# A change to a kernel

A Trainium2 kernel in raw Bass. Each change is traced through the code before it is run; then its result is given, and at the end why.

## The inputs

From the reference program:

~~~python
D_MODEL = 1024
BATCH = 1
SEQ = 512
DEPTH = 1
DEC_BATCH = 8
DEC_SEQ = 4
PAST_LEN = 4096
PAGE_SIZE = 128
GLA_HEADS = 4
GLA_DK = D_MODEL // 16
GLA_DV = D_MODEL // 8
GLA_QK = GLA_HEADS * GLA_DK
GLA_V = GLA_HEADS * GLA_DV
GLA_RANK = 16
GLA_TAU = 16.0
GLA_CHUNK = 64
M_HEADS = 4
M_DH = D_MODEL // 8
M_WIDTH = M_HEADS * M_DH
M_CHUNK = 64
CONV_W = 4
FORGET_BIAS = 3.0
R_WIDTH = D_MODEL // 2
R_BLOCKS = 8
R_BS = R_WIDTH // R_BLOCKS
R_C = 8.0
D_FF = 2816
FFN_CONV_W = 3
N_BRANCH = 3
EPS = 1e-6
IN_SIZES = (GLA_QK, GLA_QK, GLA_V, GLA_V, GLA_RANK,
            M_WIDTH, M_HEADS, M_HEADS, M_WIDTH,
            R_WIDTH, R_WIDTH,
            N_BRANCH * D_MODEL)
D_IN = sum(IN_SIZES)
D_BRANCH = GLA_V + M_WIDTH + R_WIDTH
kernel_name = 'hybrid_gla_mlstm_rglru_convffn_step'
~~~

The reference program's inputs, by name, type and shape:

~~~text
x_prompt: float32 [1, 512, 1024]
x_sample: float32 [8, 4, 1024]
state_gla_S: float32 [1, 8, 4, 64, 128]
state_mlstm_C: float32 [1, 8, 4, 128, 128]
state_mlstm_n: float32 [1, 8, 4, 128]
state_mlstm_m: float32 [1, 8, 4]
state_mlstm_conv: float32 [1, 8, 3, 512]
state_rglru_h: float32 [1, 8, 512]
state_rglru_conv: float32 [1, 8, 3, 512]
state_ffn_conv: float32 [1, 8, 2, 5632]
norm_mix_g: float32 [1, 1024]
w_in: float32 [1, 1024, 6680]
b_in: float32 [1, 6680]
w_gla_a2: float32 [1, 16, 256]
b_gla_a2: float32 [1, 256]
gla_norm_g: float32 [1, 512]
mlstm_conv_w: float32 [1, 4, 512]
mlstm_conv_b: float32 [1, 512]
w_mlstm_q: float32 [1, 4, 128, 128]
w_mlstm_k: float32 [1, 4, 128, 128]
w_mlstm_v: float32 [1, 4, 128, 128]
mlstm_norm_g: float32 [1, 512]
rglru_conv_w: float32 [1, 4, 512]
rglru_conv_b: float32 [1, 512]
w_rglru_r: float32 [1, 8, 64, 64]
b_rglru_r: float32 [1, 512]
w_rglru_i: float32 [1, 8, 64, 64]
b_rglru_i: float32 [1, 512]
rglru_lambda: float32 [1, 512]
w_branch: float32 [1, 1536, 1024]
w_out: float32 [1, 1024, 1024]
norm_ffn_g: float32 [1, 1024]
w_up: float32 [1, 1024, 5632]
ffn_conv_w: float32 [1, 3, 5632]
ffn_conv_b: float32 [1, 5632]
w_down: float32 [1, 2816, 1024]
norm_f_g: float32 [1024]
~~~

## The kernel

This version passes the check below. Parts that the changes do not touch are left out, as marked.

~~~python
from contextlib import ExitStack
import numpy as np
import concourse.bass as bass
from concourse import mybir
F32 = mybir.dt.float32
F32R = mybir.dt.float32r
ALU = mybir.AluOpType
ACT = mybir.ActivationFunctionType
X = mybir.AxisListType.X
P = 128
D_MODEL, SEQ, NB, LS = 1024, 512, 8, 4
TS = NB * LS
T = SEQ + TS
HT = T // 2
DK, DV, H = 64, 128, 4
# ... lines 16 to 18 left out
MCH = 128
NMC = SEQ // MCH
CW, FW = 4, 3
# ... lines 22 to 33 left out
PW = CW - 1 + SEQ
SW = CW - 1 + LS
PADM = PW + NB * SW
CONVM = PADM - (CW - 1)
# ... lines 38 to 50 left out
P_G2, P_GG, P_MG, P_MCW, P_MCB, P_RCW, P_RCB, P_BR, P_BI, P_LAM = 52, 60, 64, 68, 84, 88, 104, 108, 112, 116
P_FW, P_FB, P_A2 = 128, 128 + 3 * 2 * NF, 128 + 4 * 2 * NF
PAR_N = P_A2 + 2
# ... lines 54 to 64 left out
def layer(nc, io):
    ctx = ExitStack()
    with ctx:
        sems = {}
        def s(name):
            if name not in sems:
                sems[name] = ctx.enter_context(nc.semaphore("s_" + name))
            return sems[name]
        BASE = 16512
        def at(name, shape, off, dt=F32):
            return nc.alloc_sbuf_tensor_at(name, shape, dt, offset=BASE + off)
        def up32(n):
            return (n + 31) // 32 * 32
        TB = T * 4
        RXB = up32(4 * PADM * 4)
# ... lines 80 to 89 left out
        par = at("par", [P, PAR_N + KD], o + 1024)
# ... lines 91 to 95 left out
        kw = at("kw", [P, H, P], o)
        vt = at("vt", [P, H, P + 1], o + 2048)
        arg = at("arg", [P, H, P], o + 4128)
# ... lines 99 to 127 left out
        pm = at("pm", [P, 4, PADM], o)
        xs2 = at("xs2", [TS, D_MODEL], o)
        o += RXB
        w0 = o
        mcv = at("mcv", [P, H, T], o)
        mk = at("mk", [P, H, T], o + 4 * TB)
        mq = at("mq", [P, H, T], o + 8 * TB)
# ... lines 135 to 147 left out
        rt = [at(f"rt{i}", [P, PADM], w0 + 12288 + i * 2304) for i in range(6)]
# ... lines 149 to 164 left out
        sel = at("sel", [4, H, P], o + 2336)
        wa2 = at("wa2", [RANK, 2 * P], o + 4384)
        wq = at("wq", [P, 3, H, P], o + 5408)
        bd = at("bd", [P, 2, 4, P], o + 11552)
        ch = at("ch", [P, NB, P], o + 11552)
        cols = at("cols", [P, 5, 100], o + 15648)
        ecol = at("ecol", [P, 5, 68], o + 17664)
        rowb = at("rowb", [4, T], o + 19040)
# ... lines 173 to 179 left out
        ch_buf = [ch, at("ch1", [P, NB, P], w0 - RXB), at("ch2", [P, NB, P], w0 - RXB + 4096)]
# ... lines 181 to 184 left out
        mstat = sml[:, 116:126]
# ... lines 186 to 192 left out
        graw = at("graw", [KD, P], w0 + 24576)
        r64 = at("r64", [P, T], early + 4 * TB)
        h0raw = at("h0raw", [NB, 512], early + 5 * TB)
        nraw = at("nraw", [NB * H, P], early + 5 * TB + 2048)
        f0 = rest
        hh = at("hh", [P, NF, T], f0, F32R)
        hl = at("hl", [P, NF, T], f0 + NF * TB, F32R)
        fraw = at("fraw", [2 * NB, 2 * D_FF], w0)
        f1 = f0 + 2 * NF * TB
# ... lines 202 to 208 left out
        ssa = at("ssa", [P, T], f2 + 6016 + TB)
        fstat = at("fstat", [P, 10], f2 + 6016 + 2 * TB)
        assert BASE + f2 + 6016 + 2 * TB + 64 <= 229368
        fout = at("fout", [2 + 2 * NB, 2 * D_FF], 36864)
# ... lines 213 to 219 stand in the diff
        def halves(i):
            return pair(i).rearrange("p (a b) -> p a b", a=2)[:, :, 0:HT]
        def split(ap):
            return ap.rearrange("p (a b) -> p a b", a=2)
        def bank(i):
            return ps[:, i * 512:(i + 1) * 512]
        def sam(ap, width=SW):
# ... lines 227 to 233 stand in the diff
            return slice(CHUNK * k, CHUNK * (k + 1)) if k < NCH else slice(SEQ, T)
        def mcols(c):
            return slice(MCH * c, MCH * (c + 1)) if c < NMC else slice(SEQ, T)
        visits = {}
        def plan(u, part, *what):
            visits.setdefault((u, part), []).extend(what)
        plan(1, 0, ("a2", 0))
        plan(3, 0, ("decays", 0))
        plan(5, 0, ("rows", 0))
        plan(8, 0, ("gprep", 0))
        for k in range(NCH + 3):
            plan(10 + k, 0, ("gla", k))
        for h in range(H):
            plan(20 + h, 0, ("gd", h))
        plan(23, 0, ("csn", 0), ("rgc", 0))
        plan(24, 0, ("gfin", 0))
# ... lines 250 to 259 stand in the diff
            seq += [[("mA", c)], [("mB", c)], [("mC", c)]]
        seq += [[("mA", NMC)]]
        for h in range(H):
            seq += [[("sH", h)], [("sI", h)]]
        seq[-1].append(("sN", 0))
        seq += [[("mC", NMC)], [("mout", 0), ("mfin", 0)]]
        for slot, steps in zip(slots, seq):
            plan(*slot, *steps)
# ... lines 268 to 271 left out
        def _(sp):
# ... lines 273 to 314 left out
            for n, name in enumerate(("w_mlstm_q", "w_mlstm_k", "w_mlstm_v")):
                sp.dma_start(wq[:, n], io[name][0].rearrange("h d e -> d h e")).then_inc(s("wq_in"), 16)
# ... lines 317 to 324 left out
            for n in range(3):
                gates = tiles(w_in, C_GATE + GATE_OF[n] * D_MODEL, KD)
                rows_ = BRANCH_ROWS[n]
                outs = w_branch[rows_:rows_ + 512, :].rearrange("(k p) (m c) -> m p k c", p=P, c=P)
                u0 = U_GB + KD * n
                def pair_of_units(i):
                    for r in range(2):
# ... lines 332 to 334 left out
                        sp.dma_start(stage[:, slot, KT_IN:KT_GB], one(outs, i * 2 + r)).then_inc(s(f"branch{slot}"), 16)
# ... lines 336 to 369 left out
        def _(pool):
            done = [0]
            def then(ins):
                done[0] += 1
                ins.then_inc(s("pool_step"), 1)
                pool.wait_ge(s("pool_step"), done[0])
# ... lines 376 to 389 left out
            for t, v, fill in ((negs, 0.0, NEG), (caus, 1.0, 0.0)):
# ... lines 391 to 393 left out
                pick(view, ALU.is_ge, fill, 0, [[-LS, NB], [0, LS]], 1).then_inc(s("masks"), 1)
            then(pool.memset(blk[:], 1.0))
            then(pick(blk[:], ALU.is_ge, 0.0, 0, [[-LS, NB]], 1))
            pick(blk[:], ALU.is_ge, 0.0, LS - 1, [[LS, NB]], -1).then_inc(s("masks"), 1)
            then(pool.memset(blkc[:], 0.0))
            pick(blkc[:].rearrange("p a (b t) -> p a b t", t=LS), ALU.not_equal, 1.0, 0,
                 [[1, NB], [-1, NB], [0, LS]], 0).then_inc(s("masks"), 1)
            then(pool.memset(sel[:], 0.0))
            pick(sel[:], ALU.not_equal, 1.0, 0, [[-1, H], [0, P]], 1).then_inc(s("masks"), 1)
# ... lines 403 to 409 left out
        def _(pe):
            mm = nc.tensor.matmul
            def tr(out, in_, k):
                return nc.tensor.transpose(out, in_, ident[0:k, 0:k])
# ... lines 414 to 423 left out
            def unit(u, slot, dst, hi, lo):
                pe.wait_ge(s("lo"), u + 1)
                gemm(halves(dst), slot, 0, KT_IN, x_of(hi), x_of(lo)).then_inc(s("gemm"), 1)
            def start():
                pe.wait_ge(s("ident"), 1)
                pe.wait_ge(s("gain_in"), 16)
                tr(bank(7)[:, 0:KD], graw[:], KD).then_inc(s("par_tr"), 1)
# ... lines 431 to 451 left out
                tr(bank(4)[:, P + n1:PAR_N], praw[0:n2, 2, :], n2).then_inc(s("par_tr"), 1)
# ... lines 453 to 458 left out
                tr(bank(5)[:, 224:256], nraw[0:NB * H, :], NB * H).then_inc(s("par_tr"), 1)
            def v_a2(_):
                pe.wait_ge(s("evac"), 1)
                pe.wait_ge(s("wa2_m0_in"), 32)
                pe.wait_ge(s("par"), 2)
# ... lines 464 to 477 left out
            def v_gla(k):
# ... lines 479 to 486 left out
                if 1 <= k <= NCH + 1:
                    c = k - 1
                    n = CHUNK if c < NCH else TS
                    cs = prompt_cols(c)
# ... lines 491 to 507 left out
                if k <= NCH:
                    n = CHUNK if k < NCH else TS
                    cs = prompt_cols(k)
                    if k == 0:
                        pe.wait_ge(s("ke"), 1)
                        pe.wait_ge(s("evac"), U_MU)
                        pe.wait_ge(s("cols"), 1)
                        pe.wait_ge(s("ecol"), 1)
# ... lines 516 to 543 left out
            def v_cs(w):
# ... lines 545 to 549 left out
            def v_rg(i):
# ... lines 551 to 557 left out
                if i == 2:
                    pe.wait_ge(s("state_rows"), 2)
                for w in range(2):
                    for r in range(2):
                        n = CONVM // 2
                        ins = mm(bank(4 + 2 * w + r)[:, 0:n], bd[:, w, i, :], rt[i % 2][:, r * n:(r + 1) * n],
                                 start=True, stop=True)
                ins.then_inc(s("rg_mm"), 1)
            def v_rh(_):
                pe.wait_ge(s("or"), 4)
                pe.wait_ge(s("rg_copied"), 4)
# ... lines 569 to 586 stand in the diff
                if c == 0:
                    pe.wait_ge(s("mq"), H)
                    pe.wait_ge(s("mk"), H)
                else:
# ... lines 591 to 608 stand in the diff
                if c:
                    pe.wait_ge(s("mC"), c)
                else:
                    pe.wait_ge(s("ct0"), 1)
                for h in range(H):
                    ins = mm(bank(6 + h // 2)[:, (h % 2) * 129:(h % 2) * 129 + 129], mq[:, h, mcols(c)], ct[:, h, :],
                             start=True, stop=True)
                ins.then_inc(s("mB"), 1)
            def v_mC(c):
                n = MCH if c < NMC else TS
                pe.wait_ge(s("num"), c + 1)
                if c < NMC:
                    for h in range(H):
                        ins = mm(bank(4 + h // 2)[:, (h % 2) * 129:(h % 2) * 129 + 129], kw[:, h, :], vt[:, h, :],
                                 start=True, stop=True)
                    ins.then_inc(s("mU"), 1)
                pe.wait_ge(s("hn"), c + 1)
                for h in range(H):
                    ins = tr(bank(6)[:, h * P:h * P + n], ti[0:n, h, 0:P], n)
                ins.then_inc(s("m3"), 1)
# ... lines 629 to 635 stand in the diff
                for b in range(NB):
                    ins = tr(ps[:, 2048 + b * P:2048 + (b + 1) * P], ch_buf[h % 3][:, b, :], P)
                ins.then_inc(s("ch_tr"), 1)
            def v_sI(h):
# ... lines 640 to 643 left out
                for b in range(NB):
                    mm(bank(6)[0:TS, 0:129], qbm[:, b, :], cts[:, b, :], start=b == 0, stop=b == NB - 1)
                mm(bank(7)[0:TS, 0:129], pt[0:TS, h, 0:TS], vt[0:TS, h, :], start=True, stop=True)
                mm(bank(7)[:, 256:256 + NB], kw[0:TS, h, :], blk[:], start=True, stop=True)
                for g in range(2):
                    ins = mm(bank(4 + g), vt[0:TS, h, 0:P], kwb[:, 4 * g:4 * g + 4, :], start=True, stop=True)
                ins.then_inc(s("sI"), 1)
            def v_mout(_):
                pe.wait_ge(s("ch_new"), H)
                pe.wait_ge(s("m3_copied"), NMC + 1)
                for h in range(H):
                    tr(bank(4)[:, h * P:(h + 1) * P], ct[:, h, 0:P], P)
                tr(bank(5)[0:H, 0:P], ct[:, :, P], P)
                tr(bank(5)[0:NB * H, P:2 * P], nt, P).then_inc(s("state_tr"), 1)
# ... lines 658 to 664 stand in the diff
                    parts[what](k)
            def gb_unit(n, slot, hi, lo, u, between):
                pe.wait_ge(s("lo"), u + 1)
                if not isinstance(n, int) or n:
                    pe.wait_ge(s("gate_ev"), n)
                gemm(halves(0), slot, 0, KT_IN, x_of(xh), x_of(xl)).then_inc(s("gate_mm"), 1)
# ... lines 671 to 673 left out
                gemm(halves(1), slot, KT_IN, 4, x_of(hi), x_of(lo)).then_inc(s("gemm"), 1)
# ... lines 675 to 696 left out
            pe.wait_ge(s("state_rows"), 5)
            for j in range(KD):
# ... lines 699 to 702 left out
                tr(pair(2 + j % 2)[:, SEQ:T], xs2[:, j * P:(j + 1) * P], TS).then_inc(s("xt_tr"), 1)
# ... lines 704 to 766 left out
        def _(act):
            func = nc.scalar.activation
            done = [0]
            def then(ins):
                done[0] += 1
                ins.then_inc(s("act_step"), 1)
                act.wait_ge(s("act_step"), done[0])
            eps, one = cst[:, 0:1], cst[:, 1:2]
            outs = [0]
# ... lines 776 to 778 left out
            def hi(u):
# ... lines 780 to 787 left out
                func(whi[:, slot, 0:kt], stage[:, slot, 0:kt], ACT.Copy).then_inc(s("hi"), 1)
            def hi_at(k, u0, kt):
# ... lines 790 to 794 left out
                func(whi[:, slot, 0:kt], stage[:, slot, 0:kt], ACT.Copy).then_inc(s("hi"), 1)
            for t in range(4):
                act.dma_start(xtok[:, t, :], io["x_prompt"][0, t * P:(t + 1) * P, :]).then_inc(s(f"tokens{t}"), 16)
            act.dma_start(xtok[0:TS, 4, :], io["x_sample"].rearrange("b t d -> (b t) d")).then_inc(s("tokens4"), 16)
            act.wait_ge(s("cleared"), 2)
            func(cst[:, 3:4], one, ACT.Sqrt)
            for t in range(5):
# ... lines 802 to 811 stand in the diff
                func(xh[:, j, :], pair(j % 4)[:, 0:T], ACT.Copy, scale=par[:, P_G1 + j:P_G1 + j + 1]).then_inc(s("xh"), 1)
            def to_padded(dst, src, bias):
                func(dst[:, CW - 1:CW - 1 + HT], src[:, 0, :], ACT.Identity, bias=bias)
                func(dst[:, CW - 1 + HT:PW], src[:, 1, 0:SEQ - HT], ACT.Identity, bias=bias)
                return func(sam(dst[:, PW:PADM])[:, :, CW - 1:SW], src[:, 1, SEQ - HT:HT].rearrange("p (b t) -> p b t", t=LS),
                            ACT.Identity, bias=bias)
            def evac(u):
                src = halves(u % 2)
                act.wait_ge(s("gemm"), u + 1)
                if u == U_SMALL:
                    act.wait_ge(s("bsmall_in"), 48)
                    act.wait_ge(s("xl"), KD)
                    func(split(ga[:]), src[0:RANK], ACT.Identity, bias=cst[0:RANK, 2:3])
                    func(split(rowi[:]), src[32:32 + H], ACT.Identity, bias=cst[32:32 + H, 2:3])
                    ins = func(split(rowf[:, 0:T]), src[64:64 + H], ACT.Identity, bias=cst[64:64 + H, 2:3])
                elif u < U_MU:
                    i = u - U_QKV
                    if i == 0:
                        act.wait_ge(s("par"), 2)
# ... lines 831 to 852 left out
            def v_a2(_):
                act.wait_ge(s("a2"), 1)
                for j in range(2):
                    func(split(g1[:, j, :]), a2v[:, j], ACT.Abs, bias=par[:, P_A2 + j:P_A2 + j + 1]).then_inc(s("g_abs"), 1)
# ... lines 857 to 860 left out
                func(lz, lz, ACT.Exp, scale=-1.0).then_inc(s("lam"), 1)
                then(func(ra[:, 0:T], ra[:, 0:T], ACT.Exp, scale=-1.0))
                func(g1[:], g1[:], ACT.Ln, bias=one).then_inc(s("g_ln"), 1)
                func(ra[:, 0:T], ra[:, 0:T], ACT.Ln, bias=one[0:4]).then_inc(s("row_ln"), 1)
            def v_decays(_):
                act.wait_ge(s("bc"), 2)
                func(g1[:], bc[:], ACT.Exp, scale=1.0 / 16).then_inc(s("decays"), 1)
                func(kd[:], bc[:], ACT.Exp, scale=-1.0 / 16).then_inc(s("decays"), 1)
            def v_rows(_):
                act.wait_ge(s("cols"), 1)
                func(dcb, bank(5)[:, P:P + 48], ACT.Exp)
                func(ecol[:, 0:4, :], cols[:, 0:4, 32:100], ACT.Exp)
                func(ecol[0:TS, 4, :], cols[0:TS, 4, 32:100], ACT.Exp).then_inc(s("ecol"), 1)
                store(io["p_mlstm_m"].rearrange("l b h -> h (l b)"), rm[:, SEQ:SEQ + 1])
                store(io["s_mlstm_m"].rearrange("l b h -> h (l b)"), rm[:, SEQ + 5:SEQ + 5 * NB + 1:5])
            def v_gprep(_):
                act.wait_ge(s("out"), outs[0])
# ... lines 878 to 881 left out
                func(g1[:], g1[:], ACT.Exp, scale=1.0 / 16).then_inc(s("ee"), 1)
# ... lines 883 to 886 left out
            def v_gla(k):
                if k >= 2:
# ... lines 889 to 891 left out
                    func(gv[:, :, prompt_cols(c)], bank(7)[:, 0:H * CHUNK].rearrange("p (h t) -> p h t", h=H)[:, :, 0:n],
                         ACT.Copy).then_inc(s("t3_copied"), 1)
                if 1 <= k <= NCH + 1:
# ... lines 895 to 899 left out
                    func(ot[0:n], bank(6)[0:n].rearrange("p (h d) -> p h d", h=H), ACT.Copy).then_inc(s("ot"), 1)
                if k <= NCH:
# ... lines 902 to 905 left out
                    func(ket[0:n], bank(5)[0:n, 0:2 * P].rearrange("p (j d) -> p j d", j=2), ACT.Copy).then_inc(s("ket"), 1)
                    func(gvt[0:n], bank(4)[0:n].rearrange("p (h d) -> p h d", h=H), ACT.Copy).then_inc(s("gvt"), 1)
                if 1 <= k <= NCH + 1:
# ... lines 909 to 911 left out
                    func(grs[0:n], gsum[0:n], ACT.Sqrt, bias=eps[0:n], scale=1.0 / DV).then_inc(s("grs"), 1)
# ... lines 913 to 916 left out
            def v_cs(w):
                act.wait_ge(s("state_tr"), w + 1)
                r = rout[w]
                func(r[:], bank(4 + w)[0:27], ACT.Copy).then_inc(s("state_rows"), 1)
                act.wait_ge(s("state_rows"), w + 1)
# ... lines 922 to 924 left out
            def v_gfin(_):
                act.wait_ge(s("out"), outs[0])
                act.nop().then_inc(s("stored"), 1)
# ... lines 928 to 930 left out
            def v_rg(i):
# ... lines 932 to 934 left out
                c0 = CONVM // 2
                v = [pair(2 + w).rearrange("p (a b) -> p a b", a=2)[:, :, 0:c0] for w in range(2)]
                func(rt[2][:, 0:CONVM].rearrange("p (a b) -> p a b", a=2), v[0], ACT.Sigmoid, bias=par[:, P_BR + i:P_BR + i + 1])
                func(rt[3][:, 0:CONVM].rearrange("p (a b) -> p a b", a=2), v[1], ACT.Sigmoid, bias=par[:, P_BI + i:P_BI + i + 1])\
# ... lines 939 to 941 left out
                then(func(rt[2][:, 0:CONVM], rt[2][:, 0:CONVM], ACT.Tanh, scale=c4[:, i:i + 1]))
                func(rt[4][:, 0:CONVM], rt[2][:, 0:CONVM], ACT.Sqrt).then_inc(s("rg_u"), 1)
            def v_rh(_):
                act.wait_ge(s("out"), outs[0])
                act.wait_ge(s("state_tr"), 3)
                func(hrow[:], bank(4)[0:9], ACT.Copy).then_inc(s("state_rows"), 1)
# ... lines 948 to 981 stand in the diff
            def v_mB(c):
                rms_of(c, MCH)
            def v_mC(c):
                n = MCH if c < NMC else TS
                act.wait_ge(s("m3"), c + 1)
                func(mq[:, :, mcols(c)], bank(6).rearrange("p (h t) -> p h t", h=H)[:, :, 0:n], ACT.Copy)\
# ... lines 988 to 994 stand in the diff
                if h == 1:
                    act.wait_ge(s("ch_out"), 16)
                    act.dma_start(ch_buf[0][:], io["state_mlstm_C"][0].rearrange("b h v k -> h v b k")[3])\
# ... lines 998 to 1001 left out
                func(cts[:, :, 0:P], ps[:, 2048:3072].rearrange("p (b k) -> p b k", b=NB), ACT.Copy).then_inc(s("cts"), 1)
            def v_sI(h):
                act.wait_ge(s("ch_new"), h + 1)
                act.dma_start(io["s_mlstm_C"][0].rearrange("b h v k -> h v b k")[h], ch_buf[h % 3][:])\
                   .then_inc(s("ch_out"), 16)
            def v_sN(_):
                rms_of(NMC, TS)
            def v_mout(_):
                act.wait_ge(s("state_tr"), 4)
                act.wait_ge(s("hn"), NMC + 1)
                func(arg[:], bank(4).rearrange("p (h k) -> p h k", h=H), ACT.Copy).then_inc(s("state_rows"), 1)
                func(pt[0:NB * H, 0:2, :], bank(5)[0:NB * H, 0:2 * P].rearrange("p (a k) -> p a k", a=2), ACT.Copy)\
                    .then_inc(s("state_rows"), 1)
                act.wait_ge(s("state_rows"), 5)
                store(io["p_mlstm_C"][0, 0].rearrange("h v k -> v h k"), arg[:])
                store(io["p_mlstm_n"][0, 0], pt[0:H, 0, :])
                store(io["s_mlstm_n"][0].rearrange("b h k -> (b h) k"), pt[0:NB * H, 1, :])
            def v_mfin(_):
                act.wait_ge(s("ch_out"), 64)
                act.wait_ge(s("gated"), 1)
                func(omh[:], mq[:], ACT.Copy).then_inc(s("branch_hi"), 1)
# ... lines 1023 to 1029 stand in the diff
                    parts[what](k)
            for u in range(U_GB):
                act.wait_ge(s("gemm"), u + 1)
                hi(u + 2)
                evac(u)
                visit(u, 0)
            def gate(n, col):
# ... lines 1037 to 1039 left out
                func(split(sg[:]), halves(0), ACT.Sigmoid, bias=col).then_inc(s("gate_ev"), 1)
            for n in range(2 * KD):
                u = U_GB + n
                g = PB_GATE + GATE_OF[n // KD] * KD + n % KD
                gate(n, par[:, g:g + 1])
# ... lines 1045 to 1048 left out
            def gb_mlstm(i, r, hi_next):
# ... lines 1050 to 1052 left out
                func(mh[:, bass.ds(i * 2 + r, 1), :], mix[:, bass.ds(i * 2 + r, 1), :], ACT.Copy).then_inc(s("mh"), 1)
# ... lines 1054 to 1057 left out
            for r in range(2):
# ... lines 1059 to 1062 left out
                func(mh[:, 2 * i + r, :], mix[:, 2 * i + r, :], ACT.Copy).then_inc(s("mh"), 1)
            act.wait_ge(s("out"), outs[0])
            act.nop().then_inc(s("stored"), 1)
# ... lines 1066 to 1074 left out
            def up_hi(j):
# ... lines 1076 to 1078 left out
                func(dst[:, SEQ:T].rearrange("p (b t) -> p b t", t=LS),
                     fsam(hp[:, FPW:PADF])[:, :, 0:LS], ACT.Copy).then_inc(s("hh"), 1)
# ... lines 1081 to 1085 left out
            func(split(rstd[:]), halves(2), ACT.Sqrt, bias=eps, scale=1.0 / D_MODEL).then_inc(s("std"), 1)
# ... lines 1087 to 1100 left out
            for g in range(6):
                n = (8 if g < 5 else 2 * NF - 40) * P
                act.wait_ge(s("fns_tr"), g + 1)
                func(fout[:, 8 * g * P:8 * g * P + n], pair(2 + g % 2)[0:2 + 2 * NB, 0:n], ACT.Copy).then_inc(s("fout"), 1)
# ... lines 1105 to 1118 left out
            act.wait_ge(s("out"), outs[0])
        @block.vector
        def _(dve):
            v = nc.vector
            done = [0]
            def then(ins):
                done[0] += 1
                ins.then_inc(s("dve_step"), 1)
                dve.wait_ge(s("dve_step"), done[0])
            def conv(out, row, n, taps, w, b):
                then(v.tensor_scalar(out, row[:, 0:n], w(0), b, ALU.mult, ALU.add))
                for j in range(1, taps):
                    ins = v.scalar_tensor_tensor(out=out, in0=row[:, j:j + n], scalar=w(j), in1=out,
                                                 op0=ALU.mult, op1=ALU.add)
                    if j < taps - 1:
                        then(ins)
                return ins
# ... lines 1136 to 1147 left out
            v.tensor_copy(par[:, P_G1:P_G1 + KD], bank(7)[:, 0:KD]).then_inc(s("gain"), 1)
            dve.wait_ge(s("rms"), 1)
# ... lines 1150 to 1152 left out
            for t in range(5):
                n = P if t < 4 else TS
                v.tensor_scalar(dt_[0:n, t, :], ident[0:n, :], mstat[0:n, 5 + t:6 + t], None, ALU.mult).then_inc(s("diag"), 1)
# ... lines 1156 to 1161 left out
            v.tensor_copy(par[:, P:PAR_N], bank(4)[:, P:PAR_N]).then_inc(s("par"), 1)
# ... lines 1163 to 1169 left out
            v.tensor_copy(nt, bank(5)[:, 224:256]).then_inc(s("par"), 1)
            dve.wait_ge(s("par"), 2)
# ... lines 1172 to 1198 left out
            def v_rows(_):
# ... lines 1200 to 1229 left out
                v.tensor_tensor(rr[:, NMC:NMC + NB], last[1], before[1], ALU.add).then_inc(s("rows"), 1)
                dve.wait_ge(s("rows_tr"), 1)
                v.tensor_copy(cols[:, 0:4, :], bank(4)[:, 0:400].rearrange("p (c x) -> p c x", c=4))
                v.tensor_copy(cols[0:TS, 4, :], bank(5)[0:TS, 0:100]).then_inc(s("cols"), 1)
# ... lines 1234 to 1315 left out
            def v_gfin(_):
# ... lines 1317 to 1323 left out
                dve.wait_ge(s("stored"), 1)
                v.tensor_tensor(ogl[:], gv[:], ogh[:].bitcast(F32), ALU.subtract).then_inc(s("og"), 1)
            def v_rgc(i):
# ... lines 1327 to 1329 left out
                conv(rt[i % 2][:, 0:CONVM], rx[:, i, :], CONVM, CW, lambda j: par[:, P_RCW + 4 * j + i:P_RCW + 4 * j + i + 1],
                     par[:, P_RCB + i:P_RCB + i + 1]).then_inc(s("xc"), 1)
                dve.wait_ge(s("xc"), i + 1)
            def v_rg(i):
                if i < 3:
                    v_rgc(i + 1)
                xc = rt[i % 2][:, 0:CONVM]
                a, h, b, r = (t[:, 0:CONVM] for t in rt[2:])
# ... lines 1338 to 1346 left out
                v.memset(rt[2][:, PW - 1:PW - 1 + 7 * NB:SW], 0.0)
                then(v.tensor_copy(rt[4][:, PW - 1:PW - 1 + 7 * NB:SW], h0t[:, NB * i:NB * i + NB]))
                then(v.tensor_tensor_scan(h, a, b, 0.0, ALU.mult, ALU.add))
                v.tensor_copy(rhn[:, i, 0:1], h[:, SEQ - 1:SEQ])
                v.tensor_copy(rhn[:, i, 1:9], rt[3][:, PW + LS - 1:PADM:SW])
                v.tensor_tensor(r[:, 0:SEQ], h[:, 0:SEQ], ry[:, i, 0:SEQ], ALU.mult)
                v.tensor_tensor(r[:, SEQ:T].rearrange("p (b t) -> p b t", t=LS), sam(rt[3][:, PW:PADM])[:, :, 0:LS],
                                ry[:, i, SEQ:T].rearrange("p (b t) -> p b t", t=LS), ALU.mult).then_inc(s("rg_o"), 1)
# ... lines 1355 to 1385 stand in the diff
            def head_out(c, n):
                then(v.scalar_tensor_tensor(out=mden[0:n], in0=num[0:n, :, P], scalar=-1.0, in1=num[0:n, :, P],
                                            op0=ALU.mult, op1=ALU.max))
                then(v.tensor_tensor(mden[0:n], mden[0:n], ecol[0:n, c, 32:36], ALU.max))
                then(v.reciprocal(mrec[0:n], mden[0:n]))
                then(v.tensor_tensor(arg[0:n], num[0:n, :, 0:P], num[0:n, :, 0:P], ALU.mult))
                then(v.tensor_reduce(msum[0:n], arg[0:n], X, ALU.add))
# ... lines 1393 to 1398 left out
            def v_mB(c):
                dve.wait_ge(s("mB"), c + 1)
                if c:
                    dve.wait_ge(s("m3"), c)
                for g in range(2):
                    w = each(ecol[:, c, 2 * g:2 * g + 2], P + 1)
# ... lines 1405 to 1413 left out
            def v_mC(c):
                if c < NMC:
                    dve.wait_ge(s("mU"), c + 1)
# ... lines 1417 to 1419 left out
                                                     op0=ALU.mult, op1=ALU.add)
                    ins.then_inc(s("mC"), 1)
                    dve.wait_ge(s("mC"), c + 1)
            def v_sH(h):
# ... lines 1424 to 1429 stand in the diff
                    .then_inc(s("qbm"), 1)
            def v_sI(h):
                d = dcb[:, 12 * h + NMC:12 * h + NMC + NB]
                nh = nt.rearrange("p (b h) -> p b h", h=H)[:, :, h]
                c_ = ch_buf[h % 3]
# ... lines 1435 to 1439 left out
                then(v.tensor_scalar(ti[0:TS, h, :], bank(6)[0:TS, 0:129], ecol[0:TS, NMC, h:h + 1], None, ALU.mult))
# ... lines 1441 to 1443 left out
            def v_sN(_):
                dve.wait_ge(s("snum"), H)
                dve.wait_ge(s("m3"), NMC)
                head_out(NMC, TS)
                v.nop().then_inc(s("num"), 1)
            def v_mfin(_):
                dve.wait_ge(s("evac"), U_GB)
                dve.wait_ge(s("m3_copied"), NMC + 1)
                for h in range(H):
                    ins = v.scalar_tensor_tensor(out=mq[:, h, :], in0=mq[:, h, :], scalar=par[:, P_MG + h:P_MG + h + 1],
                                                 in1=mo[:, h, :], op0=ALU.mult, op1=ALU.mult)
                ins.then_inc(s("gated"), 1)
                dve.wait_ge(s("branch_hi"), 1)
                dve.wait_ge(s("mqk_mm"), 2 * H)
                v.tensor_tensor(oml[:], mq[:], omh[:].bitcast(F32), ALU.subtract).then_inc(s("om"), 1)
# ... lines 1459 to 1465 stand in the diff
                    parts[what](k)
            for u in range(U_GB):
                visit(u, 0)
            def mixed(n, u, dst, add):
                dve.wait_ge(s("gemm"), u + 1)
                dve.wait_ge(s("gate_ev"), n + 1)
                if not add:
                    v.tensor_tensor(split(dst), split(sg[:]), halves(1), ALU.mult).then_inc(s("br_ev"), 1)
                    return
                v.tensor_tensor(split(sg[:]), split(sg[:]), halves(1), ALU.mult).then_inc(s("br_mul"), 1)
# ... lines 1476 to 1481 left out
            with dve.Fori(0, KD // 2) as i:
                for r in range(2):
                    n = i * 2 + (2 * KD + r)
                    m = bass.ds(i * 2 + r, 1)
# ... lines 1486 to 1492 stand in the diff
            v.memset(up[:, :, 0:FW - 1], 0.0)
            v.memset(ssa[:], 0.0).then_inc(s("ssa"), 1)
            def residual(k, r):
                m = bass.ds(k * 2 + r, 1) if not isinstance(k, int) else slice(2 * k + r, 2 * k + r + 1)
                dve.wait_ge(s("gemm"), k * 2 + (U_OUT + r + 1))
                x = xt[:, m, :].rearrange("p a t -> p (a t)")
                v.tensor_tensor(split(x), split(x), halves(r), ALU.add).then_inc(s("x1"), 1)
# ... lines 1500 to 1503 left out
                g = par[:, bass.ds(k * 2 + (P_G2 + r), 1)] if not isinstance(k, int) else par[:, P_G2 + 2 * k + r:P_G2 + 2 * k + r + 1]
# ... lines 1505 to 1518 left out
            def up_tile(j, r):
# ... lines 1520 to 1526 left out
                v.tensor_tensor(fsam(row[:, FPW:PADF])[:, :, FW - 1:FSW],
                                src[:, 1, SEQ - HT:HT].rearrange("p (b t) -> p b t", t=LS),
                                rstd[:, SEQ:T].rearrange("p (b t) -> p b t", t=LS), ALU.mult).then_inc(s("uev"), 1)
# ... lines 1530 to 1560 left out
            with dve.Fori(0, KD // 2) as i:
                for r in range(2):
                    dve.wait_ge(s("gemm"), i * 4 + (U_DOWN + 2 * r + 2))
                    x = xt[:, bass.ds(i * 2 + r, 1), :].rearrange("p a (h t) -> p (a h) t", h=2)
                    v.tensor_tensor(x, x, halves(r), ALU.add).then_inc(s("x2"), 1)
# ... lines 1566 to 1586 left out
    arrays, io = {}, {}
# ... lines 1588 to 1590 left out
        io[name] = nc.dram_tensor(name, a.shape, mybir.dt.from_np(a.dtype), kind="ExternalInput").ap()
    for name, shape in _shapes():
        io[name] = nc.dram_tensor(name, shape, F32, kind="ExternalOutput").ap()
# ... lines 1594 to 1596 left out
~~~

## The check

Each version is built for the chip and then run in the instruction-level simulator with its race detector on. The run must end, and the outputs must be finite and agree with the reference within bounds. A version can fail by a data race, a semaphore race, a deadlock, NaN or inf, wrong values, a read of memory that it has not written, or a refusal by the build. The simulator fills memory that was never written with NaN and refuses most reads of bytes that still belong to an earlier tile.

## Change 1, to the kernel above

~~~diff
--- before.py
+++ after.py
@@ -213,7 +213,7 @@
         gfb = at("gfb", [P, D_MODEL], 36864 + 22528)
         yo = at("yo", [P, 2, D_MODEL], 36864 + 26624)
         rout = [at(f"rout{i}", [27, 512], w0 + 8192 + 2048 * i) for i in range(2)]
-        hrow = at("hrow", [9, 512], w0)
+        hrow = at("hrow", [9, 512], w0 + 10240)
         ps = ctx.enter_context(nc.psum_tensor("ps", [P, 8 * 512], F32))
         def pair(i):
             return ps[:, i * 1024:(i + 1) * 1024]
@@ -227,7 +227,6 @@
             return ap.rearrange("p (b w) -> p b w", w=width)
         def fsam(ap):
             return ap.rearrange("p (b w) -> p b w", w=FSW)
-        macc = [at(f"macc{i}", [P, PADM], w0 + 8 * TB + 2304 * i) for i in range(2)]
         def each(ap, n):
             return ap.unsqueeze(2).broadcast_to([ap.shape[0], ap.shape[1], n])
         def prompt_cols(k):
@@ -250,10 +249,12 @@
         for i in range(4):
             plan(24 + 2 * i, 0, ("rg", i))
         plan(27, 0, ("cs", 0), ("cs", 1))
-        plan(31, 0, ("mconv", 0))
-        plan(32, 1, ("rh", 0))
-        plan(32, 0, ("mprep", 0))
-        plan(33, 1, ("mqk", 0))
+        plan(29, 0, ("mconv", 0))
+        plan(31, 1, ("mconv", 1))
+        plan(31, 0, ("msilu", 0), ("msilu", 1), ("mconv", 2), ("mconv", 3))
+        plan(32, 1, ("rh", 0), ("msilu", 2), ("msilu", 3), ("mprep", 0))
+        plan(32, 0, ("mqk", 0), ("mqk", 1))
+        plan(33, 1, ("mqk", 2), ("mqk", 3))
         slots = [(33, 0)] + [(u, p) for u in range(34, U_GB + 2 * KD) for p in (1, 0)]
         seq = []
         for c in range(NMC):
@@ -569,18 +570,18 @@
                 for i in range(4):
                     ins = tr(bank(4)[0:9, i * P:(i + 1) * P], rhn[:, i, :], P)
                 ins.then_inc(s("state_tr"), 1)
-            def v_mqk(_):
-                pe.wait_ge(s("wq_in"), 48)
-                pe.wait_ge(s("state_rows"), 3)
-                for h in range(H):
-                    pe.wait_ge(s("mcv"), h + 1)
-                    for w in range(2):
-                        if h:
-                            pe.wait_ge(s("mq" if w == 0 else "mk"), h)
-                        for r in range(2):
-                            ins = mm(bank(4 + 2 * w + r)[:, 0:HT], wq[:, w, h, :], mcv[:, h, r * HT:(r + 1) * HT],
-                                     start=True, stop=True)
-                        ins.then_inc(s("mqk_mm"), 1)
+            def v_mqk(h):
+                if h == 0:
+                    pe.wait_ge(s("wq_in"), 48)
+                    pe.wait_ge(s("state_rows"), 3)
+                pe.wait_ge(s("mcv"), h + 1)
+                for w in range(2):
+                    if h:
+                        pe.wait_ge(s("mq" if w == 0 else "mk"), h)
+                    for r in range(2):
+                        ins = mm(bank(4 + 2 * w + r)[:, 0:HT], wq[:, w, h, :], mcv[:, h, r * HT:(r + 1) * HT],
+                                 start=True, stop=True)
+                    ins.then_inc(s("mqk_mm"), 1)
             def v_mA(c):
                 n = MCH if c < NMC else TS
                 cs = mcols(c)
@@ -591,18 +592,21 @@
                     pe.wait_ge(s("mC"), c)
                     pe.wait_ge(s("m3_copied"), c)
                 for h in range(H):
-                    tr(bank(4)[0:n, h * P:(h + 1) * P], mk[:, h, cs], P)
+                    ins = mm(bank(7)[0:n, h * P:h * P + n], sel[:, h, 0:n], rowb[:, cs], start=True, stop=True)
+                ins.then_inc(s("mF"), 1)
+                for h in range(H):
+                    ins = mm(bank(6)[0:n, h * P:h * P + n], mk[:, h, cs], mq[:, h, cs], start=True, stop=True)
+                ins.then_inc(s("mKQ"), 1)
                 for h in range(H):
                     x = pm[:, h, CW - 1 + MCH * c:CW - 1 + MCH * (c + 1)] if c < NMC else mus[:, h, :]
                     mm(bank(5)[0:n, h * P:(h + 1) * P], x, wq[:, 2, h, :], start=True, stop=True)
                 for h in range(H):
-                    mm(bank(6)[0:n, h * P:h * P + n], mk[:, h, cs], mq[:, h, cs], start=True, stop=True)
-                for h in range(H):
-                    ins = mm(bank(7)[0:n, h * P:h * P + n], sel[:, h, 0:n], rowb[:, cs], start=True, stop=True)
+                    ins = tr(bank(4)[0:n, h * P:(h + 1) * P], mk[:, h, cs], P)
                 ins.then_inc(s("mA"), 1)
             def v_mB(c):
                 pe.wait_ge(s("pt"), c + 1)
-                pe.wait_ge(s("mkv"), c + 1)
+                pe.wait_ge(s("kw"), c + 1)
+                pe.wait_ge(s("vt"), c + 1)
                 for h in range(H):
                     mm(bank(4 + h // 2)[:, (h % 2) * 129:(h % 2) * 129 + 129], pt[:, h, :], vt[:, h, :],
                        start=True, stop=True)
@@ -629,7 +633,8 @@
             def v_sH(h):
                 pe.wait_ge(s(f"ch_in{h}"), 16)
                 if h == 0:
-                    pe.wait_ge(s("mkv"), NMC + 1)
+                    pe.wait_ge(s("kw"), NMC + 1)
+                    pe.wait_ge(s("vt"), NMC + 1)
                     pe.wait_ge(s("pt"), NMC + 1)
                 else:
                     pe.wait_ge(s("ch_new"), h)
@@ -658,7 +663,7 @@
             def nothing(_):
                 pass
             parts = {"a2": v_a2, "csn": nothing, "decays": nothing, "rgc": nothing, "mconv": nothing, "rows": v_rows, "gprep": nothing, "gla": v_gla, "gd": v_gd, "gfin": nothing,
-                     "cs": v_cs, "rg": v_rg, "rh": v_rh, "mprep": nothing, "mqk": v_mqk, "mA": v_mA, "mB": v_mB,
+                     "cs": v_cs, "rg": v_rg, "rh": v_rh, "mprep": nothing, "msilu": nothing, "mqk": v_mqk, "mA": v_mA, "mB": v_mB,
                      "mC": v_mC, "sH": v_sH, "sI": v_sI, "sN": nothing, "mout": v_mout, "mfin": nothing}
             def visit(u, part):
                 for what, k in visits.get((u, part), []):
@@ -802,10 +807,10 @@
                 n = P if t < 4 else TS
                 act.wait_ge(s(f"tokens{t}"), 16)
                 then(func(junk[0:n], xtok[0:n, t, :], ACT.Square, accum_out=mstat[0:n, t:t + 1]))
+            then(func(mstat[:, 5:9], mstat[:, 0:4], ACT.Sqrt, bias=eps, scale=1.0 / D_MODEL))
+            func(mstat[0:TS, 9:10], mstat[0:TS, 4:5], ACT.Sqrt, bias=eps[0:TS], scale=1.0 / D_MODEL).then_inc(s("rms"), 1)
             hi(0)
             hi(1)
-            then(func(mstat[:, 5:9], mstat[:, 0:4], ACT.Sqrt, bias=eps, scale=1.0 / D_MODEL))
-            func(mstat[0:TS, 9:10], mstat[0:TS, 4:5], ACT.Sqrt, bias=eps[0:TS], scale=1.0 / D_MODEL).then_inc(s("rms"), 1)
             act.wait_ge(s("gain"), 1)
             for j in range(KD):
                 act.wait_ge(s("xn_mm"), j + 1)
@@ -948,34 +953,35 @@
                 act.wait_ge(s("state_rows"), 3)
                 store(io["p_rglru_h"][0], hrow[0:1])
                 store(io["s_rglru_h"][0], hrow[1:9])
+            def v_msilu(h):
+                if h == 0:
+                    act.wait_ge(s("out"), outs[0])
+                act.wait_ge(s("mconv"), h + 1)
+                acc = rt[h % 2]
+                func(mcv[:, h, 0:SEQ], acc[:, 0:SEQ], ACT.Silu)
+                func(mcv[:, h, SEQ:T].rearrange("p (b t) -> p b t", t=LS),
+                     acc[:, PW:PW + NB * SW].rearrange("p (b w) -> p b w", w=SW)[:, :, 0:LS], ACT.Silu).then_inc(s("mcv"), 1)
             def v_mprep(_):
                 act.wait_ge(s("out"), outs[0])
-                for h in range(H):
-                    act.wait_ge(s("mconv"), h + 1)
-                    acc = macc[h % 2]
-                    func(mcv[:, h, 0:SEQ], acc[:, 0:SEQ], ACT.Silu)
-                    func(mcv[:, h, SEQ:T].rearrange("p (b t) -> p b t", t=LS),
-                         acc[:, PW:PW + NB * SW].rearrange("p (b w) -> p b w", w=SW)[:, :, 0:LS], ACT.Silu).then_inc(s("mcv"), 1)
-            def v_mqk(_):
-                for h in range(H):
-                    act.wait_ge(s("mqk_mm"), 2 * h + 1)
-                    if h == 0:
-                        act.wait_ge(s("mcv"), H)
-                    func(split(mq[:, h, :]), halves(2), ACT.Copy).then_inc(s("mq"), 1)
-                act.dma_start(ch_buf[0][:], io["state_mlstm_C"][0].rearrange("b h v k -> h v b k")[0])\
-                   .then_inc(s("ch_in0"), 16)
+                act.nop().then_inc(s("stored"), 1)
+            def v_mqk(h):
+                act.wait_ge(s("mqk_mm"), 2 * h + 1)
+                func(split(mq[:, h, :]), halves(2), ACT.Copy).then_inc(s("mq"), 1)
+                if h == H - 1:
+                    act.dma_start(ch_buf[0][:], io["state_mlstm_C"][0].rearrange("b h v k -> h v b k")[0])\
+                       .then_inc(s("ch_in0"), 16)
             def v_mA(c):
                 n = MCH if c < NMC else TS
+                act.wait_ge(s("arg"), c + 1)
+                for h in range(H):
+                    ins = func(arg[0:n, h, 0:n], arg[0:n, h, 0:n], ACT.Exp, bias=cols[0:n, c, h:h + 1])
+                ins.then_inc(s("mE"), 1)
                 act.wait_ge(s("mA"), c + 1)
                 if c:
                     act.wait_ge(s("mU"), min(c, NMC))
                 for h in range(H):
-                    func(kw[0:n, h, :], bank(4)[0:n, h * P:(h + 1) * P], ACT.Copy, scale=ecol[0:n, c, 64 + h:65 + h])
-                func(vt[0:n, :, 0:P], bank(5)[0:n].rearrange("p (h d) -> p h d", h=H), ACT.Copy).then_inc(s("mkv"), 1)
-                act.wait_ge(s("arg"), c + 1)
-                for h in range(H):
-                    ins = func(arg[0:n, h, 0:n], arg[0:n, h, 0:n], ACT.Exp, bias=cols[0:n, c, h:h + 1])
-                ins.then_inc(s("mE"), 1)
+                    ins = func(kw[0:n, h, :], bank(4)[0:n, h * P:(h + 1) * P], ACT.Copy, scale=ecol[0:n, c, 64 + h:65 + h])
+                ins.then_inc(s("kw"), 1)
             def rms_of(c, n):
                 act.wait_ge(s("msum"), c + 1)
                 func(mrs[0:n], msum[0:n], ACT.Sqrt, bias=eps[0:n], scale=1.0 / P).then_inc(s("mrs"), 1)
@@ -988,7 +994,7 @@
                     .then_inc(s("m3_copied"), 1)
             def v_sH(h):
                 if h == 0:
-                    act.wait_ge(s("mkv"), NMC + 1)
+                    act.wait_ge(s("vt"), NMC + 1)
                     for q in (1, 2):
                         act.dma_start(ch_buf[q][:], io["state_mlstm_C"][0].rearrange("b h v k -> h v b k")[q])\
                            .then_inc(s(f"ch_in{q}"), 16)
@@ -1023,7 +1029,7 @@
             def nothing(_):
                 pass
             parts = {"a2": v_a2, "csn": nothing, "decays": v_decays, "rgc": nothing, "mconv": nothing, "rows": v_rows, "gprep": v_gprep, "gla": v_gla, "gd": nothing, "gfin": v_gfin,
-                     "cs": v_cs, "rg": v_rg, "rh": v_rh, "mprep": v_mprep, "mqk": v_mqk, "mA": v_mA, "mB": v_mB,
+                     "cs": v_cs, "rg": v_rg, "rh": v_rh, "mprep": v_mprep, "msilu": v_msilu, "mqk": v_mqk, "mA": v_mA, "mB": v_mB,
                      "mC": v_mC, "sH": v_sH, "sI": v_sI, "sN": v_sN, "mout": v_mout, "mfin": v_mfin}
             def visit(u, part):
                 for what, k in visits.get((u, part), []):
@@ -1355,31 +1361,34 @@
                 dve.wait_ge(s("rg_o"), i + 1)
                 then(v.tensor_copy(orh[:, i, 0:T], rt[5][:, 0:T]))
                 v.tensor_tensor(orl[:, i, :], rt[5][:, 0:T], orh[:, i, 0:T].bitcast(F32), ALU.subtract).then_inc(s("or"), 1)
-            def v_mconv(_):
-                for h in range(H):
-                    if h >= 2:
-                        dve.wait_ge(s("mcv"), h - 1)
-                    conv(macc[h % 2][:, 0:CONVM], pm[:, h, :], CONVM, CW,
-                         lambda j: par[:, P_MCW + 4 * j + h:P_MCW + 4 * j + h + 1],
-                         par[:, P_MCB + h:P_MCB + h + 1]).then_inc(s("mconv"), 1)
+            def v_mconv(h):
+                if h >= 2:
+                    dve.wait_ge(s("mcv"), h - 1)
+                conv(rt[h % 2][:, 0:CONVM], pm[:, h, :], CONVM, CW,
+                     lambda j: par[:, P_MCW + 4 * j + h:P_MCW + 4 * j + h + 1],
+                     par[:, P_MCB + h:P_MCB + h + 1]).then_inc(s("mconv"), 1)
             def v_mprep(_):
                 for h in range(H):
                     v.tensor_copy(mus[:, h, :].rearrange("p (b t) -> p b t", t=LS), sam(pm[:, h, PW:PADM])[:, :, CW - 1:SW])
                 v.memset(vt[:, :, P:P + 1], 1.0)
                 v.memset(ct[:], 0.0).then_inc(s("ct0"), 1)
                 dve.wait_ge(s("ct0"), 1)
-            def v_mqk(_):
-                for h in range(H):
-                    dve.wait_ge(s("mqk_mm"), 2 * h + 2)
-                    v.tensor_scalar(split(mk[:, h, :]), halves(3), float(P) ** -0.5, None, ALU.mult).then_inc(s("mk"), 1)
+            def v_mqk(h):
+                if h == 0:
+                    dve.wait_ge(s("mcv"), H)
+                    dve.wait_ge(s("stored"), 2)
+                dve.wait_ge(s("mqk_mm"), 2 * h + 2)
+                v.tensor_scalar(split(mk[:, h, :]), halves(3), float(P) ** -0.5, None, ALU.mult).then_inc(s("mk"), 1)
             def v_mA(c):
                 n = MCH if c < NMC else TS
-                dve.wait_ge(s("mA"), c + 1)
-                if c:
-                    dve.wait_ge(s("mB"), c)
+                dve.wait_ge(s("mF"), c + 1)
                 mask = negm[:] if c < NMC else negs[:]
                 v.tensor_tensor(arg[0:n, :, 0:n], bank(7)[0:n].rearrange("p (h t) -> p h t", h=H)[:, :, 0:n],
                                 mask.unsqueeze(1).broadcast_to([n, H, n]), ALU.add).then_inc(s("arg"), 1)
+                dve.wait_ge(s("mA"), c + 1)
+                if c:
+                    dve.wait_ge(s("mU"), min(c, NMC))
+                v.tensor_copy(vt[0:n, :, 0:P], bank(5)[0:n].rearrange("p (h d) -> p h d", h=H)).then_inc(s("vt"), 1)
                 dve.wait_ge(s("mE"), c + 1)
                 v.tensor_tensor(pt[0:n, :, 0:n], arg[0:n, :, 0:n],
                                 bank(6)[0:n].rearrange("p (h t) -> p h t", h=H)[:, :, 0:n], ALU.mult).then_inc(s("pt"), 1)
@@ -1424,6 +1433,7 @@
                 if h:
                     dve.wait_ge(s("sI"), h)
                 dve.wait_ge(s("mqk_mm"), 2 * H)
+                dve.wait_ge(s("kw"), NMC + 1)
                 v.tensor_copy(cts[:, :, P], nt.rearrange("p (b h) -> p b h", h=H)[:, :, h]).then_inc(s("cts"), 1)
                 v.tensor_tensor(kwb[:], kw[0:TS, h, :].unsqueeze(1).broadcast_to([TS, NB, P]), each(blk[:], P), ALU.mult)
                 v.tensor_tensor(qbm[:], mq[:, h, SEQ:T].unsqueeze(1).broadcast_to([P, NB, TS]), blkc[:], ALU.mult)\
@@ -1459,7 +1469,7 @@
             def nothing(_):
                 pass
             parts = {"a2": v_a2, "csn": v_csn, "decays": nothing, "rgc": v_rgc, "mconv": v_mconv, "rows": v_rows, "gprep": v_gprep, "gla": v_gla, "gd": v_gd, "gfin": v_gfin,
-                     "cs": nothing, "rg": v_rg, "rh": nothing, "mprep": v_mprep, "mqk": v_mqk, "mA": v_mA, "mB": v_mB,
+                     "cs": nothing, "rg": v_rg, "rh": nothing, "mprep": v_mprep, "msilu": nothing, "mqk": v_mqk, "mA": v_mA, "mB": v_mB,
                      "mC": v_mC, "sH": v_sH, "sI": v_sI, "sN": v_sN, "mout": nothing, "mfin": v_mfin}
             def visit(u, part):
                 for what, k in visits.get((u, part), []):
@@ -1486,7 +1496,7 @@
                     mixed(n, i * 2 + (U_GB + 2 * KD + r), mix[:, m, :].rearrange("p a t -> p (a t)"), True)
                     dve.wait_ge(s("mh"), i * 2 + (r + 1))
                     v.tensor_tensor(ml[:, m, :], mix[:, m, :], mh[:, m, :].bitcast(F32), ALU.subtract).then_inc(s("ml"), 1)
-            dve.wait_ge(s("stored"), 2)
+            dve.wait_ge(s("stored"), 3)
             for j in range(KD):
                 dve.wait_ge(s("xt_tr"), j + 1)
                 v.tensor_copy(xt[:, j, :], pair(2 + j % 2)[:, 0:T]).then_inc(s("xt"), 1)
~~~

### Trace

**Step 1. Hunks in order.**
- `hrow` moves from `w0` to `w0 + 10240`.
- `macc` goes.
- The plan splits `mconv`, `msilu`, `mqk` per head over (29,0) to (33,1).
- PE `v_mqk(h)` is per head, banks 4 to 7.
- PE `v_mA` reorders to bank 7 (`mF`), 6 (`mKQ`), 5, 4 (`mA`). `v_mB` and `v_sH` wait on `kw` and `vt` instead of `mkv`.
- ACT: the two rms `Sqrt` calls go before `hi(0)`. `v_msilu` reads `rt[h % 2]`, `v_mprep` increments `stored`, `v_mqk` is per head, and `v_mA` does exp first, then `kw`. `v_sH` waits on `vt`.
- DVE: `v_mconv(h)` writes `rt[h % 2]`. `v_mqk(0)` waits `mcv` 4 and `stored` 2. `v_mA` copies `vt`. `v_sH` waits on `kw`. The final `stored` wait becomes 3.

**Step 2. Bytes relative to w0.** TB = 2176 and PADM = 515 + 56 = 571, so an `rt` row takes 2284 bytes.
- `mcv` is 0..8704, `mk` 8704..17408, `mq` 17408..26112.
- `rt0` is 12288..14572, `rt1` 14592..16876, `rt2` 16896..19180, and `rt5` ends at 26092.
- `rout0` is 8192..10240. `rout1` and the new `hrow` are both 10240..12288.

No buffer grows, so no space sum is needed.

**Step 3. Does `hrow` destroy `rout1` before its stores finish?** ACT `v_rh` opens with `act.wait_ge(s("out"), outs[0])`, covering every store so far, including those of `v_cs` at (27,0). The copy follows. The write is ordered.

**Step 4. Do all slots exist?** The units before the gates are 2+2+4+4+1+4+4+4+4 = 29, so U_GB is 29 by the input sizes. The passing plan already uses (u,1) for 32 upward, in the gate/branch loop that starts at `u = U_GB + n`. Slot (31,1) is in the same loop, n = 2. The DVE loop lines are left out. The order is rg2 at 28, `mconv` 0 at 29, rg3 at 30, `mconv` 1 at (31,1), then (31,0).

**Step 5. Does `mconv` overwrite a live `rt`?** `mconv(0)` writes `rt[0]` after DVE `v_rg(2)`. That visit used `xc = rt[0]`, and PE's `rg_mm` on it precedes the gates that DVE consumed. `v_rg(3)` uses `rt[1]` and `rt[2:]`, and `if i < 3` stops another `v_rgc`. So `rt[0]` keeps the convolution through unit 30. `mconv(1)` writes `rt[1]` after `v_rg(3)`, whose `rg_o` wait is passed. `mconv(2)` waits `mcv` 1 and `mconv(3)` waits `mcv` 2, the silus that read the same slot. The reads of `pm` come after DVE has consumed ACT results issued after the evacuations of those units. The silu view spans 515..571 but takes `0:LS`, so its last column is 567, inside CONVM = 568.

**Step 6. `mcv` against older tenants.** `mcv[3]` is 6528..8704 and meets `rout0`. `v_msilu(0)` waits for `out`, which ends the `rout` reads. `hrow` no longer sits under `mcv[0]`, which is now written before `v_rh`. Whether `rhn`, read by PE at (32,1), lies elsewhere is in left-out lines.

**Step 7. `mk` against its tenants.** `mk[0]` is 8704..10880 and `mk[1]` 10880..13056, over `hrow`, `rt0` and the `rout` pair. DVE waits `mcv` 4 (silu reads done) and `stored` 2. The second `stored` comes from `act.nop()` after `act.wait_ge(s("out"), outs[0])`, and that sum includes the `hrow` stores. The nop guards DMAs waited for on the sequencer itself, not an ACT datapath result, so the Trainium skill's PSUM warning that a nop increment is no completion signal does no harm here. `mk[3]` up to 17408 meets `rt2`, finished in rg3.

**Step 8. `mq` against `rt2`..`rt5`.** ACT writes `mq[0]` after `mqk_mm` 1. PE issued that after `v_rh`, which waits `or` 4 and `rg_copied` 4, so DVE's reads of `rt[5]` are over. The removed `mcv` H wait protected `macc`, which lay at 17408 under `mq`; nothing of it remains there.

**Step 9. `mqk` by hand.** h = 0: PE waits `state_rows` 3 (bank 4 copied), `mcv` 1, and writes banks 4,5, then 6,7. ACT copies at `mqk_mm` 1, DVE at 2. h = 1: PE waits `mq` 1 and `mk` 1. DVE's `mk` 1 needs `mcv` 4 and `stored` 2, both produced by ACT at (32,1), before its `mqk` visits. h = 3: `mq` 3, `mk` 3, then counts 7 and 8. Is there a cycle? ACT's `msilu(2)` and `(3)` need `mconv` 3 and 4 from DVE (31,0), which need `mcv` 1 and 2 from ACT (31,0). That chain is forward only.

**Step 10. `v_mA`, c = 0, 2, 4.**
- c = 0: PE has `mq` 4 and `mk` 4, so all four banks are free. DVE reads bank 7 at `mF` 1 while PE fills 6, 5, 4, all different banks. ACT exps on `arg` 1 and gives `mE` 1 before waiting `mA`. DVE waits `mA` 1, copies bank 5, then `mE` 1, and reads bank 6. ACT reads bank 4.
- c = 2: PE waits `mC` 2 and `m3_copied` 2, so the readers of 4,5,7 (DVE) and 6 (ACT) have gone. The `vt` and `kw` writers wait `mU` 2, after PE's read of them in `v_mC(1)`. `mU` 2 also implies `mB` 2, so `pt` is free, which replaces the removed `mB` wait. `arg` is written earlier, but its last users are DVE's own ordered work and the exp behind `mE`.
- c = 4: `min(c, NMC)` is 4, reached by `v_mC(3)`.

**Step 11. Consumers of `mkv`.** PE `v_mB` waits `pt`, `kw`, `vt`, so bank 4 (ACT) and bank 5 (DVE) are read before they are rewritten. `v_sH(0)` waits all three at 5. DVE's `kwb` read of `kw` lost its cover when `mE` moved ahead, and the new `dve.wait_ge(s("kw"), NMC + 1)` supplies it. ACT loads `ch1` and `ch2` over `pm` after `vt` 5, which implies `mA` 5 and PE's last `pm` read. Nothing increments or waits on `mkv` in the printed lines, and `mKQ` is only incremented.

**Step 12. Early `Sqrt` and `mprep`.** The `mstat` inputs are each closed by `then`, and the `act_step` counts stay sequential. `v_mprep` on DVE moves to (32,1), before `gemm` 33 orders it after PE `v_rh`. It writes `mus`, `vt`, `ct`; only an overlap with `rhn` would matter, and those addresses are partly left out.

**Step 13. `stored`.** Increments come from ACT in order: `gfin`, `mprep`, after the last gate/branch units. The DVE waits are 1, 2, 3. Another waiter in left-out lines cannot be judged.

**Step 14. Operands.** The DVE `vt` copy reads fp32 PSUM and writes SBUF from partition 0, which is legal. The matmuls keep their shapes.

**Step 15. Weighing.** No fault follows from the printed lines. The riskiest new access is DVE's `mk[0]`/`mk[1]` write over `hrow` and `rt0`, closed by the `mcv` H and `stored` 2 waits. Residual risk lies in unseen addresses around unit 31. A pass is forecast.

Verdict before the run: it passes the check (chance of passing: 80 in 100).

### Result

The version passed the check.

## Why change 1 passed

A near version failed with a data race:

~~~text
RaceCondition: Single-core race (core 0)
READ(kw_60) without proper synchronization with prior op WRITE(kw_60) which is Activation instruction #280, but this READ is only synchronized with Activation instructions through #279.
Prior Instruction I-6147 : ACT Activation wait:S[s_mU]>=4 out=[dt.float32@kw_60_set:[[512, 32], [1, 128]]] in=[dt.float32@ps_set+2048:[[4096, 32], [1, 128]], 0, dt.float32@ecol_137_set+336:[[340, 32], [1, 1]], 0] func=ActivationFunctionType.Copy 
Current Instruction I-7299 : DVE TensorTensor out=[dt.float32@kwb_118_set:[[1024, 32], [1, 1024]]] in=[dt.float32@kw_60_set:[[512, 32], [0, 8], [1, 128]], dt.float32@blk_129_set:[[8, 32], [1, 8], [0, 128]]] op=AluOpType.mult 
~~~

From that version to this one:

~~~diff
--- before.py
+++ after.py
@@ -1434,4 +1434,5 @@
                     dve.wait_ge(s("sI"), h)
                 dve.wait_ge(s("mqk_mm"), 2 * H)
+                dve.wait_ge(s("kw"), NMC + 1)
                 v.tensor_copy(cts[:, :, P], nt.rearrange("p (b h) -> p b h", h=H)[:, :, h]).then_inc(s("cts"), 1)
                 v.tensor_tensor(kwb[:], kw[0:TS, h, :].unsqueeze(1).broadcast_to([TS, NB, P]), each(blk[:], P), ALU.mult)
~~~

The most fragile place is the DVE read of `kw` in `v_sH`. In the kernel before the change, ACT's `v_mA` wrote `kw` and `vt` first and the exponentials last. DVE's `dve.wait_ge(s("mE"), c + 1)` therefore also covered `kw`. The change moves the exponentials and `mE` ahead of the `kw` copies, so `mE` no longer says anything about `kw`. DVE now copies `vt` itself, and its wait on `mA` does not cover this chunk's `kw` copies.

The new `dve.wait_ge(s("kw"), NMC + 1)` restores the order: the fifth `kw` increment sits on the last head's copy of the sample chunk.

The near version lacks only that line. Its message names the pair: an ACT Copy into `kw` with scale from `ecol` under `S[s_mU]>=4`, so chunk 4, and DVE's `kwb` multiply. DVE was synchronised only through Activation #279, while the write is #280; #279 is likely the last exponential, which carries `mE`.

PE's own `kw` wait in its `v_sH` does not help, because DVE's first `kwb` multiply waits on nothing PE issues after it. The deciding rule comes from the code and the message: a wait covers another engine only up to the instruction that increments the semaphore.

On a chip. No chip run of this version is shown, and a pass in the simulator leaves that open.

The trace in hindsight. The forecast was right. Step 11 decided it: it saw that the `kwb` read "lost its cover when `mE` moved ahead" and closed it with the new `kw` wait, which is exactly what the near version lacks. The recount of addresses, of the 29 units and of the semaphore values agrees.



Steps 6 and 12 left the addresses of `rhn` open, step 13 other waiters on `stored`, and step 4 the DVE gate loop; these rested on left-out lines. The pass settles them for the simulator only. Step 15 ranked the `mk` write over `hrow` and `rt0` as riskiest; its closing waits are real, but no run shows the version without them (not run).

To carry over. When an instruction that increments a semaphore is moved ahead of other writes on its engine, list every reader that relied on that semaphore for those writes, and check that each is still ordered after them, by its own wait on the later increment or through an engine that has waited for it.
